# A change to a kernel

A Trainium2 kernel in Tile. Each change is traced through the code before it is run; then its result is given, and at the end why.

## The inputs

From the reference program:

~~~python
D_MODEL = 1024
BATCH = 1
SEQ = 1024
DEPTH = 2
N_MIXERS = 2
N_HEADS = 16
HEAD_DIM = D_MODEL // N_HEADS
CONV_WIDTH = 3
BRANCHES = ((128, 1), (512, 4), (2048, 16))
NUM_BUCKETS = 32
MAX_DISTANCE = 2048
D_FF = ((8 * D_MODEL // 3 + 255) // 256) * 256
EPS = 1e-6
NEG_INF = -1e30
kernel_name = "hybrid_shortconv_dilated_attn_swiglu"
_drawn_inputs = setup_inputs
def setup_inputs(seed: int = 0) -> dict:
    key = jax.random.key(seed)
    ks = jax.random.split(key, 14)
    n_conv = (DEPTH + 1) // 2
    n_attn = DEPTH // 2
    f32 = jnp.float32
    nrm = lambda k, shape, scale: jax.random.normal(k, shape, f32) * scale
    return {
        "x": nrm(ks[0], (BATCH, SEQ, D_MODEL), 1.0),
        "mix_norm": 1.0 + nrm(ks[1], (DEPTH, D_MODEL), 0.05),
        "ffn_norm": 1.0 + nrm(ks[2], (DEPTH, D_MODEL), 0.05),
        "final_norm": 1.0 + nrm(ks[3], (D_MODEL,), 0.05),
        "conv_w_in": nrm(ks[4], (n_conv, D_MODEL, 3 * D_MODEL), D_MODEL ** -0.5),
        "conv_kernel": nrm(ks[5], (n_conv, CONV_WIDTH, D_MODEL), CONV_WIDTH ** -0.5),
        "conv_w_out": nrm(ks[6], (n_conv, D_MODEL, D_MODEL), D_MODEL ** -0.5),
        "attn_w_qkv": nrm(ks[7], (n_attn, D_MODEL, 3 * D_MODEL), D_MODEL ** -0.5),
        "attn_w_out": nrm(ks[8], (n_attn, D_MODEL, D_MODEL), D_MODEL ** -0.5),
        "rel_bias": nrm(ks[9], (NUM_BUCKETS, N_HEADS), 0.2),
        "ffn_w_gate": nrm(ks[10], (DEPTH, D_MODEL, D_FF), D_MODEL ** -0.5),
        "ffn_w_up": nrm(ks[11], (DEPTH, D_MODEL, D_FF), D_MODEL ** -0.5),
        "ffn_w_down": nrm(ks[12], (DEPTH, D_FF, D_MODEL), D_FF ** -0.5),
    }
def setup_inputs(seed=0):
    import zlib
    import numpy as np
    out = dict(_drawn_inputs(seed))
    spreads = {}
    factors = {'rel_bias': 3.245}
    for name, (base, spread) in spreads.items():
        noise = np.random.default_rng([zlib.crc32(name.encode()), seed]).standard_normal(out[name].shape)
        drawn = base * np.exp(spread * noise) if base else spread * noise
        out[name] = __import__('jax').numpy.asarray(drawn.astype(out[name].dtype))
    for name, factor in factors.items():
        out[name] = (out[name] * factor).astype(out[name].dtype)
    return out
~~~

## The kernel

This version passes the check below. Parts that the changes do not touch are left out, as marked.

~~~python
import math
from contextlib import ExitStack
import numpy as np
import concourse.bass as bass
import concourse.tile as tile
from concourse import bass_isa, mybir
from concourse._compat import with_exitstack
F32 = mybir.dt.float32
F32R = mybir.dt.float32r
AF = mybir.ActivationFunctionType
ALU = mybir.AluOpType
PSUM = bass.MemoryType.PSUM
DRAM = bass.MemoryType.DRAM
S = 1024
D = 1024
DF = 2816
H = 16
KT = D // 128
FT = DF // 128
HALF = 512
NPAIR = H // 2
EPS = 1e-6
NEG = -1e30
# ... lines 24 to 29 stand in the diff
L1 = 15 * A1 + 16
L2 = 3 * A2 + 64
G0 = N1
G3 = G0 + N2
NG = G3 + 64
def t5_bucket(dist):
    exact = NBUCKET // 2
    df = np.maximum(dist, 1).astype(np.float32)
    large = exact + (np.log(df / np.float32(exact)) / np.float32(math.log(MAXDIST / exact))
                     * np.float32(NBUCKET - exact)).astype(np.int32)
    return np.where(dist < exact, dist, np.minimum(large, NBUCKET - 1))
def bucket_rows():
    oh = np.zeros((NBUCKET + 1, NG), np.float32)
    def put(col, steps, dilation, ok):
        oh[t5_bucket(np.array(steps * dilation))[()] if ok else NBUCKET, col] = 1.0
    for f in range(N1):
        e, a = f // A1 - 15, f % A1 - 7
        d = 16 * a + e
        put(N1 - 1 - f, d, 1, 0 <= d <= 128)
    for f in range(N2):
        e, a = f // A2 - 3, f % A2 - 31
        d = 4 * a + e
        put(G0 + N2 - 1 - f, d, 4, 0 <= d <= 128)
    for a in range(64):
        put(G3 + 63 - a, a, 16, True)
    return oh
def view(t, off, dims):
    return bass.AP(tensor=t.tensor, offset=t.offset + off, ap=[t.ap[0]] + [list(d) for d in dims])
@with_exitstack
def trunk(ctx: ExitStack, tc: tile.TileContext, x, gains_in, cwi, ck, cwo, wqkv, wo, relb,
          wg, wu, wd, oneh, ident, out):
    nc = tc.nc
    consts = ctx.enter_context(tc.tile_pool(name="consts", bufs=1))
    pages = ctx.enter_context(tc.tile_pool(name="pages", bufs=1))
    psum = ctx.enter_context(tc.tile_pool(name="psum", bufs=8, space=PSUM))
# ... lines 65 to 141 stand in the diff
        for i, k in enumerate(ks):
# ... lines 143 to 159 stand in the diff
    class Norm:
# ... lines 161 to 254 stand in the diff
        nc.vector.memset(rel, NEG)
        nc.gpsimd.dma_start(rel[:NBUCKET], relb)
        t = [page("t0"), page("t1")]
        for c0, c1 in ((0, 512), (512, G0), (G0, G0 + 512), (G0 + 512, NG)):
            w, g = c1 - c0, int(c0 >= G0)
            oh = half_page("oh")
            nc.gpsimd.dma_start(oh[:NBUCKET + 1, :w], oneh[:, c0:c0 + w])
            b = bank()
            nc.tensor.matmul(b[:H, :w], rel, oh[:NBUCKET + 1, :w], start=True, stop=True)
            nc.vector.tensor_copy(t[g][:H, c0 - g * G0:c1 - g * G0], b[:H, :w])
        c0 = N2 - 1 - (3 * A2 + 31 + 63)
        b2, b3 = t[1][:H, c0:c0 + 64], t[1][:H, N2:N2 + 64]
        d, m = half_page("d"), half_page("m")
        d, m = d[:H, :64], m[:H, :64]
        nc.vector.tensor_tensor(out=m, in0=b2, in1=b3, op=ALU.max)
        nc.vector.tensor_tensor(out=d, in0=b2, in1=b3, op=ALU.min)
        nc.vector.tensor_tensor(out=d, in0=d, in1=m, op=ALU.subtract)
        nc.scalar.activation(d, d, AF.Exp)
        nc.scalar.activation(d, d, AF.Ln, bias=1.0)
        nc.vector.tensor_tensor(out=b2, in0=m, in1=d, op=ALU.add)
        nc.gpsimd.dma_start(tables[:, 0:G0], t[0][:H, :G0])
        nc.gpsimd.dma_start(tables[:, G0:G3], t[1][:H, :N2])
    def load_bias(h):
        t = scope["pool"].tile([128, L1 + L2], F32, name="bias", tag="bias", bufs=2)
        base = tables.offset + h * G3
        for r4 in range(4):
            nc.sync.dma_start(t[32 * r4:32 * r4 + 32, 0:L1],
                              bass.AP(tensor=tables.tensor, offset=base + A1 * r4, ap=[[4 * A1, 4], [1, 8], [1, L1]]))
# ... lines 283 to 293 stand in the diff
        in_class = lambda t, off=0: view(t, off, [[32, 4], [128, 4], [1, 32]])
        def class_dst(t, h):
            return view(t, h * HALF, [[128, 4], [32, 4], [1, 32]])
        def to_blocks(dst, src):
            for h in range(2):
                nc.gpsimd.tensor_copy(view(dst, h * HALF, [[128, 4], [8, 16], [1, 8]]),
# ... lines 300 to 312 stand in the diff
                        nc.vector.tensor_tensor(out=class_dst(VT[p], h), in0=in_class(b),
                                                in1=in_class(norm.rstd, h * HALF), op=ALU.mult)
                        if h == 1:
                            VB[p] = page("vb")
                            to_blocks(VB[p], VT[p])
                    elif part == 1:
                        if h == 0:
                            KS[p] = page("ka", F32R), page("kb", F32R)
                        ka, kb = KS[p]
                        t = half_page("kf")
                        nc.vector.tensor_tensor(out=class_dst(t, 0), in0=in_class(b),
                                                in1=in_class(norm.rstd, h * HALF), op=ALU.mult)
                        nc.scalar.activation(ka[0:64, s], t[0:64], AF.Copy)
                        nc.scalar.activation(kb[64:128, s], t[64:128], AF.Copy)
                        nc.vector.tensor_tensor(out=ka[64:128, s], in0=t[0:64], in1=ka[0:64, s], op=ALU.subtract)
                        nc.vector.tensor_tensor(out=kb[0:64, s], in0=t[64:128], in1=kb[64:128, s], op=ALU.subtract)
                        if h == 1:
                            KB[p] = page("kba", F32R), page("kbb", F32R)
                            to_blocks(KB[p][0], ka)
                            to_blocks(KB[p][1], kb)
                    else:
                        if h == 0:
                            QS[p] = page("qa", F32R), page("qb", F32R)
                            QLO[p] = page("ql", F32R)
                        qa, qb = QS[p]
                        t = half_page("qf")
                        nc.vector.scalar_tensor_tensor(t, b, 0.125, norm.rstd[:, s], op0=ALU.mult, op1=ALU.mult)
                        for d in (0, 64):
                            nc.scalar.activation(qa[d:d + 64, s], t[0:64], AF.Copy)
                            nc.scalar.activation(qb[d:d + 64, s], t[64:128], AF.Copy)
                        nc.vector.tensor_tensor(out=QLO[p][0:64, s], in0=t[0:64], in1=qa[0:64, s], op=ALU.subtract)
                        nc.vector.tensor_tensor(out=QLO[p][64:128, s], in0=t[64:128], in1=qb[64:128, s], op=ALU.subtract)
                    yield
        def transposes(p):
            v, vb = VT.pop(p), VB.pop(p)
            for g in range(4):
                b = bank()
                for i in range(4):
                    u = 4 * g + i
                    src = (vb if u < 8 else v)[:, u % 8 * 128:u % 8 * 128 + 128]
                    nc.tensor.transpose(b[:, i * 128:(i + 1) * 128], src, eye)
                for a in range(2):
                    nc.scalar.activation(vx[:, 4 * g:4 * g + 4, 128 * a:128 * a + 64],
                                         view(b, 64 * a, [[128, 4], [1, 64]]), AF.Copy)
                yield
        def scores(p, a, st):
            ks, qs = KS[p][a], QS[p][a]
            part = slice(64 * a, 64 * a + 64)
            kb, q2 = KB[p][a], QLO[p][part]
            bias = st["bias"]
            lf, lh, ld, lp = page("lf"), half_page("lh"), page("ld"), page("lp")
            st.update(lf=lf, lh=lh, ld=ld, lp=lp)
            def mm(o, k, u, qoff, qdims):
                k = k[:, u * 128:u * 128 + 128]
                nc.tensor.matmul(o, k, view(qs, qoff, qdims), start=True, stop=False)
                nc.tensor.matmul(o, k[part], view(q2, qoff, qdims), start=False, stop=True)
            kd = [[128, 4], [1, 32]]
            for c in range(2):
                b = bank()
                for i in range(2):
                    r4 = 2 * c + i
                    mm(b[:, 256 * i:256 * i + 256], ks, r4, r4 * 32, [[512, 2], [128, 4], [1, 32]])
                for ih in range(2):
                    nc.vector.tensor_tensor(out=view(lf, ih * HALF + 64 * c, [[128, 4], [32, 2], [1, 32]]),
                                            in0=view(b, 128 * ih, [[32, 4], [256, 2], [1, 32]]),
                                            in1=view(bias, L1 + L2 - 1 - 32 * ih, [[-A2, 4], [0, 2], [-1, 32]]),
                                            op=ALU.add)
                yield
            b = bank()
            for r4 in range(4):
                mm(b[:, 128 * r4:128 * r4 + 128], ks, 4 + r4, HALF + r4 * 32, kd)
            nc.vector.tensor_tensor(out=view(lh, 0, [[128, 4], [32, 4], [1, 32]]),
                                    in0=view(b, 0, [[32, 4], [128, 4], [1, 32]]),
                                    in1=view(bias, L1 + L2 - 1, [[-A2, 4], [0, 4], [-1, 32]]), op=ALU.add)
            m = page("m")
            st["m"] = m
            nc.vector.tensor_tensor(out=m[:, HALF:], in0=lf[:, HALF:], in1=lh, op=ALU.max)
            yield
            for j in range(0, 8, 2):
                b = bank()
                for i in range(2):
                    jj = j + i
                    if jj < 7:
                        mm(b[:, 256 * i:256 * i + 256], kb, jj,
                           blk(jj), [[blk(jj + 1) - blk(jj), 2], [32, 16], [1, 8]])
                    else:
                        mm(b[:, 256:384], kb, jj, blk(jj), [[32, 16], [1, 8]])
                nc.vector.tensor_tensor(out=view(ld, blk(j), [[32, 16], [8, 2], [1, 8]]),
                                        in0=view(b, 0, [[8, 16], [256, 2], [1, 8]]),
                                        in1=view(bias, L1 - 1, [[-A1, 16], [0, 2], [-1, 8]]), op=ALU.add)
                n = 2 if j < 6 else 1
                step = blk(j + 2) - blk(j + 1) if n == 2 else 8
                nc.vector.tensor_tensor(out=view(lp, blk(j + 1), [[32, 16], [step, n], [1, 8]]),
                                        in0=view(b, 128, [[8, 16], [256, n], [1, 8]]),
                                        in1=view(bias, L1 - 1 - 8, [[-A1, 16], [0, n], [-1, 8]]), op=ALU.add)
                if j == 2:
                    nc.vector.tensor_tensor(out=m[:, :HALF], in0=lf[:, :HALF], in1=ld[:, :HALF], op=ALU.max)
                    q = lambda t: view(t, 8, [[32, 16], [1, 24]])
                    nc.vector.tensor_tensor(out=q(m), in0=q(m), in1=q(lp), op=ALU.max)
                yield
            nc.vector.tensor_tensor(out=m[:, HALF:], in0=m[:, HALF:], in1=ld[:, HALF:], op=ALU.max)
            nc.vector.tensor_tensor(out=m[:, HALF:], in0=m[:, HALF:], in1=lp[:, HALF:], op=ALU.max)
            mb = page("mb")
            st["mb"] = mb
            nc.gpsimd.partition_all_reduce(mb, m, 128, bass_isa.ReduceOp.max)
            yield
        def softmax(st):
            lf, lh, ld, lp, mb = (st[n] for n in ("lf", "lh", "ld", "lp", "mb"))
            for dst, m in ((lf, mb), (lh, mb[:, HALF:]), (ld, mb),
                           (view(lp, 8, [[32, 16], [1, 24]]), view(mb, 8, [[32, 16], [1, 24]])),
                           (lp[:, HALF:], mb[:, HALF:])):
                nc.vector.tensor_tensor(out=dst, in0=dst, in1=m, op=ALU.subtract)
                nc.scalar.activation(dst, dst, AF.Exp)
                yield
        def values(p, a, st):
            lf, lh, ld, lp = (st[n] for n in ("lf", "lh", "ld", "lp"))
            acc = [bank(), bank()]
            kd = [[128, 4], [1, 32]]
            b1 = [[32, 16], [1, 8]]
            def mm(ih, off, dims, u, rhs, first=False, last=False):
                nc.tensor.matmul(view(acc[ih], off, dims), vx[:, u, 64 * a:64 * a + 128], rhs,
                                 start=first, stop=last)
            for ih in range(2):
                for r4 in range(4):
                    mm(ih, r4 * 32, kd, 8 + r4, view(lf, ih * HALF + r4 * 32, kd), first=r4 == 0)
                    if r4 % 2:
                        yield
            for r4 in range(4):
                mm(1, r4 * 32, kd, 12 + r4, view(lh, r4 * 32, kd))
                if r4 % 2:
                    yield
            for j in range(8):
                off = (j % 4) * 8
                mm(j // 4, off, b1, j, view(ld, blk(j), b1), last=False)
                if j:
                    mm(j // 4, off, b1, j - 1, view(lp, blk(j), b1), last=j % 4 == 3)
                yield
            o, z = st["o"], st["z"]
            n0 = slice(64 * a, 64 * a + 64)
            z0 = slice(64 - 64 * a, 128 - 64 * a)
            for ih in range(2):
                s = slice(ih * HALF, (ih + 1) * HALF)
                nc.scalar.activation(z[n0, s], acc[ih][z0], AF.Copy)
# ... lines 456 to 462 stand in the diff
            yield from softmax(st[0])
            yield "gap"
            yield from softmax(st[1])
            yield from values(p, 0, st[0])
            yield from values(p, 1, st[1])
            nc.vector.reciprocal(z, z)
            nc.vector.tensor_tensor(out=o, in0=o, in1=z, op=ALU.mult)
            nc.gpsimd.dma_start(odram[p], o)
        def merge(a, b, na, nb):
            ia = ib = 0
            da = db = False
            while not (da and db):
                if not da and (db or ia * nb <= ib * na):
                    da = next(a, StopIteration) is StopIteration
                    ia += 1
# ... lines 478 to 500 stand in the diff
            X[n] = None
        run(qkv(0, first=True))
        run(transposes(0))
        for p in range(NPAIR):
            if p < NPAIR - 1:
# ... lines 506 to 550 stand in the diff
        return w.reshape(k // 128, 128, n // 128, 128).transpose(2, 1, 0, 3).reshape(n // 128, 128, k)
    def cols(v):
        return v.reshape(-1, KT, 128).transpose(2, 0, 1)
    x = i["x"][0].T.reshape(D, 2, 32, 16).transpose(0, 1, 3, 2).reshape(KT, 128, S)
    gains = np.concatenate([i["mix_norm"], i["ffn_norm"], i["final_norm"][None]], 0)
    return dict(
        x=x, gains=cols(gains),
        conv_w_in=tiles(i["conv_w_in"][0]),
        conv_kernel=i["conv_kernel"][0].reshape(3, KT, 128).transpose(2, 1, 0),
        conv_w_out=tiles(i["conv_w_out"][0]),
        attn_w_qkv=tiles(i["attn_w_qkv"][0]), attn_w_out=tiles(i["attn_w_out"][0]),
        rel_bias=i["rel_bias"],
        ffn_w_gate=np.stack([tiles(w) for w in i["ffn_w_gate"]]),
        ffn_w_up=np.stack([tiles(w) for w in i["ffn_w_up"]]),
        ffn_w_down=np.stack([tiles(w) for w in i["ffn_w_down"]]),
        one_hot=bucket_rows(), identity=np.eye(128, dtype=np.float32),
    )
def kernel(**inputs):
    import concourse.bacc as bacc
    from concourse.bass_utils import run_bass_kernel_spmd
    nc = bacc.Bacc("TRN2", target_bir_lowering=False, num_devices=1)
    arrays, aps = {}, {}
    for name, a in layouts({k: np.asarray(v) for k, v in inputs.items()}).items():
        arrays[f"in_{name}"] = np.ascontiguousarray(a)
        aps[name] = nc.dram_tensor(f"in_{name}", a.shape, mybir.dt.from_np(a.dtype), kind="ExternalInput").ap()
    out = nc.dram_tensor("out_0", (KT, 128, S), F32, kind="ExternalOutput").ap()
    with tile.TileContext(nc) as tc:
        trunk(tc, aps["x"], aps["gains"], aps["conv_w_in"], aps["conv_kernel"],
# ... lines 579 to 582 left out
    return np.ascontiguousarray(got.reshape(D, 2, 16, 32).transpose(1, 3, 2, 0).reshape(1, S, D))
~~~

## The check

Each version is built for the chip and then run in the instruction-level simulator with its race detector on. The run must end, and the outputs must be finite and agree with the reference within bounds. A version can fail by a data race, a semaphore race, a deadlock, NaN or inf, wrong values, a read of memory that it has not written, or a refusal by the build. The simulator fills memory that was never written with NaN and refuses most reads of bytes that still belong to an earlier tile. Tile gives a tile its slot at its first write; tiles of one tag take their slots in the order in which the code first writes them, while other ready work may be reordered; a deadlock over slots is found when the kernel is built.

## Change 1, to the kernel above

~~~diff
--- before.py
+++ after.py
@@ -24,6 +24,7 @@
 NBUCKET = 32
 MAXDIST = 2048
 CHUNKS = (6, 6, 5, 5)
+PAGES = 42
 A1, E1 = 23, 31
 A2, E2 = 95, 7
 N1, N2 = A1 * E1, A2 * E2
@@ -65,77 +66,112 @@
     dram = ctx.enter_context(tc.tile_pool(name="dram", bufs=1, space=DRAM))
     ctx.enter_context(tc.manual_schedule())
     def page(name, dt=F32):
-        return pages.tile([128, 1024], dt, name=name, tag="page", bufs=45)
+        return pages.tile([128, 1024], dt, name=name, tag="page", bufs=PAGES)
     scope = {}
     def half_page(name, dt=F32):
         return scope["pool"].tile([128, 512], dt, name=name, tag="half", bufs=scope["halves"])
     def bank():
         return psum.tile([128, 512], F32, name="bank", tag="bank")
+    def half(h):
+        return slice(h * HALF, (h + 1) * HALF)
     gains = consts.tile([128, 5, KT], F32)
     taps = consts.tile([128, KT, 3], F32)
     ones = consts.tile([128, 128], F32)
     eye = consts.tile([128, 128], F32)
     eps = consts.tile([128, 1], F32)
     zcol = consts.tile([128, 2, 1], F32)
-    slabs = []
-    def slab(key, src):
-        slabs.append((key, src))
+    def split(src, dst=None):
+        w = src.shape[1]
+        if dst is None:
+            if w <= HALF:
+                t = page("w", F32R)
+                dst = t[:, :w], t[:, HALF:HALF + w]
+            else:
+                dst = page("w_hi", F32R)[:, :w], page("w_lo", F32R)[:, :w]
+        hi, lo = dst
+        nc.scalar.activation(hi, src, AF.Copy)
+        nc.vector.tensor_tensor(out=lo, in0=src, in1=hi, op=ALU.subtract)
+        return hi, lo
+    raw_src, raw_tile, raw_state = [], {}, [0]
+    ops, made, op_state = [], {}, [0, 0]
+    def load_raw(upto):
+        while raw_state[0] < min(upto + 1, len(raw_src)):
+            i = raw_state[0]
+            raw_tile[i] = page("raw")
+            nc.sync.dma_start(raw_tile[i][:, :raw_src[i].shape[1]], raw_src[i])
+            raw_state[0] += 1
+    def get_raw(i, ahead=2):
+        load_raw(i + ahead)
+        return raw_tile[i]
+    def ensure(upto):
+        while op_state[0] < min(upto + 1, len(ops)):
+            made[op_state[0]] = ops[op_state[0]][1]()
+            op_state[0] += 1
+    def take(key, ahead=1):
+        i = op_state[1]
+        assert ops[i][0] == key, (ops[i][0], key)
+        ensure(i + ahead)
+        op_state[1] += 1
+        return made.pop(i)
+    def add_slab(key, src):
+        i = len(raw_src)
+        raw_src.append(src)
+        ops.append((key, lambda: split(get_raw(i)[:, :src.shape[1]])))
+    def add_pair(u, src0, src1):
+        i = len(raw_src)
+        raw_src.extend((src0, src1))
+        t = {}
+        def combo(a, b, op):
+            c = half_page("combo")
+            nc.vector.tensor_tensor(out=c, in0=a, in1=b, op=op)
+            return c
+        a11 = lambda: get_raw(i)[:, :HALF]
+        a12 = lambda: get_raw(i)[:, HALF:]
+        a21 = lambda: get_raw(i + 1)[:, :HALF]
+        a22 = lambda: get_raw(i + 1)[:, HALF:]
+        def s2():
+            t["s1"] = combo(a21(), a22(), ALU.add)
+            t["s2"] = combo(t["s1"], a11(), ALU.subtract)
+            return split(t["s2"])
+        make = {
+            1: lambda: split(a11()), 2: lambda: split(a12()), 6: s2, 5: lambda: split(t.pop("s1")),
+            7: lambda: split(combo(a11(), a21(), ALU.subtract)), 4: lambda: split(a22()),
+            3: lambda: split(combo(a12(), t.pop("s2"), ALU.subtract)),
+        }
+        return {m: (("m", u, m), f) for m, f in make.items()}
     for j in range(KT):
         for part in (1, 2, 0):
-            slab(("ci", j, part), cwi[part * KT + j])
+            add_slab(("ci", j, part), cwi[part * KT + j])
         if j % 4 == 3:
             for n in range(KT):
-                slab(("co", j // 4, n), cwo[n][:, (j - 3) * 128:(j + 1) * 128])
+                add_slab(("co", j // 4, n), cwo[n][:, (j - 3) * 128:(j + 1) * 128])
+    def ffn_order():
+        order = [(0, 1), (0, 2), (1, 1), (1, 2)]
+        for u in range(FT):
+            order += [(u, 6), (u, 5), (u, 7)]
+            if 1 <= u < FT - 1:
+                order += [(u + 1, 1), (u + 1, 2)]
+            order += [(u, 4), (u, 3)]
+        return order
     def ffn_slabs(i):
+        units = []
+        for u in range(FT):
+            w = (wg, wu)[u % 2][i]
+            units.append(add_pair((i, u), w[u - u % 2], w[u - u % 2 + 1]))
+        ops.extend(units[u][m] for u, m in ffn_order())
         f0 = 0
         for c, nf in enumerate(CHUNKS):
-            for f in range(f0, f0 + nf):
-                slab(("g", i, f), wg[i, f])
-                slab(("u", i, f), wu[i, f])
             for n in range(KT):
-                slab(("d", i, c, n), wd[i, n][:, f0 * 128:(f0 + nf) * 128])
+                add_slab(("d", i, c, n), wd[i, n][:, f0 * 128:(f0 + nf) * 128])
             f0 += nf
     ffn_slabs(0)
     for p in range(NPAIR):
         for part in (2, 1, 0):
-            slab(("qkv", p, part), wqkv[part * KT + p])
+            add_slab(("qkv", p, part), wqkv[part * KT + p])
     for g in range(2):
         for n in range(KT):
-            slab(("ao", g, n), wo[n][:, g * 512:(g + 1) * 512])
+            add_slab(("ao", g, n), wo[n][:, g * 512:(g + 1) * 512])
     ffn_slabs(1)
-    raws, ready = {}, {}
-    state = {"raw": 0, "prep": 0, "use": 0}
-    AHEAD_RAW, AHEAD = 3, 1
-    def load_raw():
-        i = state["raw"]
-        if i >= len(slabs):
-            return
-        key, src = slabs[i]
-        raws[i] = page("raw")
-        nc.sync.dma_start(raws[i][:, :src.shape[1]], src)
-        state["raw"] += 1
-    def split(raw, w, name):
-        hi, lo = page(name + "_hi", F32R), page(name + "_lo", F32R)
-        nc.scalar.activation(hi[:, :w], raw[:, :w], AF.Copy)
-        nc.vector.tensor_tensor(out=lo[:, :w], in0=raw[:, :w], in1=hi[:, :w], op=ALU.subtract)
-        return hi, lo
-    def prep():
-        i = state["prep"]
-        if i >= len(slabs):
-            return
-        while state["raw"] <= min(i, len(slabs) - 1):
-            load_raw()
-        ready[i] = split(raws.pop(i), slabs[i][1].shape[1], "w")
-        state["prep"] += 1
-    def weights(key):
-        i = state["use"]
-        assert slabs[i][0] == key, (slabs[i][0], key)
-        while state["prep"] <= min(i + AHEAD, len(slabs) - 1):
-            prep()
-        while state["raw"] < min(i + AHEAD_RAW + 1, len(slabs)):
-            load_raw()
-        state["use"] += 1
-        return ready.pop(i)
     def product(w, ks, acts, banks):
         whi, wlo = w
         n = len(ks)
@@ -143,17 +179,24 @@
             ahi, alo = acts[k]
             a = slice(i * 128, (i + 1) * 128)
             first, last = i == 0, i == n - 1
-            for h in banks:
-                s = slice(h * HALF, (h + 1) * HALF)
-                nc.tensor.matmul(banks[h], whi[:, a], ahi[:, s], start=first, stop=False)
-                nc.tensor.matmul(banks[h], whi[:, a], alo[:, s], start=False, stop=False)
-                nc.tensor.matmul(banks[h], wlo[:, a], ahi[:, s], start=False, stop=last)
+            for (c0, c1), b in banks.items():
+                s = slice(c0, c1)
+                b = b[:, :c1 - c0]
+                nc.tensor.matmul(b, whi[:, a], ahi[:, s], start=first, stop=False)
+                nc.tensor.matmul(b, whi[:, a], alo[:, s], start=False, stop=False)
+                nc.tensor.matmul(b, wlo[:, a], ahi[:, s], start=False, stop=last)
             yield
-    def run(gen):
-        for _ in gen:
+    def run(*gens):
+        for _ in zip(*gens):
             pass
+        for g in gens:
+            for _ in g:
+                pass
+    HALVES = ((0, HALF), (HALF, S))
+    def two_banks():
+        return {c: bank() for c in HALVES}
     def both(w, ks, acts):
-        banks = {0: bank(), 1: bank()}
+        banks = two_banks()
         run(product(w, ks, acts, banks))
         return banks
     X = [None] * KT
@@ -161,94 +204,251 @@
         def __init__(self, gi):
             self.g = gi
             self.h = {}
+            self.acc = self.rstd = None
+        def gain(self, k):
+            return gains[:, self.g, k:k + 1]
+        def square(self, k, c0=0, c1=S):
+            s = slice(c0, c1)
+            if self.acc is None:
+                self.acc = page("acc")
+                self.rstd = page("rstd")
+            if k == 0:
+                nc.scalar.activation(self.acc[:, s], X[k][:, s], AF.Square)
+            else:
+                sq = page("sq")
+                nc.scalar.activation(sq[:, s], X[k][:, s], AF.Square)
+                nc.vector.tensor_tensor(out=self.acc[:, s], in0=self.acc[:, s], in1=sq[:, s], op=ALU.add)
         def add(self, k):
-            g = gains[:, self.g, k:k + 1]
             hi, lo = page("h_hi", F32R), page("h_lo", F32R)
-            nc.scalar.activation(hi, X[k], AF.Identity, scale=g)
-            nc.vector.scalar_tensor_tensor(lo, X[k], g, hi, op0=ALU.mult, op1=ALU.subtract)
+            nc.scalar.activation(hi, X[k], AF.Identity, scale=self.gain(k))
+            nc.vector.scalar_tensor_tensor(lo, X[k], self.gain(k), hi, op0=ALU.mult, op1=ALU.subtract)
             self.h[k] = (hi, lo)
             self.square(k)
-        def square(self, k):
-            if k == 0:
-                self.acc = page("acc")
-                nc.scalar.activation(self.acc, X[k], AF.Square)
-            else:
-                sq = page("sq")
-                nc.scalar.activation(sq, X[k], AF.Square)
-                nc.vector.tensor_tensor(out=self.acc, in0=self.acc, in1=sq, op=ALU.add)
-        def stats(self):
-            self.rstd = rstd = page("rstd")
-            for h in range(2):
-                s = slice(h * HALF, (h + 1) * HALF)
-                b = bank()
-                nc.tensor.matmul(b, ones, self.acc[:, s], start=True, stop=True)
-                nc.scalar.activation(rstd[:, s], b, AF.Sqrt, scale=1.0 / D, bias=eps)
-                nc.vector.reciprocal(rstd[:, s], rstd[:, s])
+        def stats(self, c0, c1):
+            w = c1 - c0
+            nt = w // 128
+            b = bank()
+            for t in range(nt):
+                nc.tensor.matmul(b[:, t:t + 1], self.acc[:, c0 + 128 * t:c0 + 128 * t + 128], ones[:, 0:1],
+                                 start=True, stop=True)
+            r = consts.tile([128, 4], F32, name="r", tag="r", bufs=2)
+            nc.scalar.activation(r[:, :nt], b[:, :nt], AF.Sqrt, scale=1.0 / D, bias=eps)
+            nc.vector.reciprocal(r[:, :nt], r[:, :nt])
+            diag = half_page("diag")
+            nc.vector.tensor_tensor(out=view(diag, 0, [[128, nt], [1, 128]]), in0=view(eye, 0, [[0, nt], [1, 128]]),
+                                    in1=view(r, 0, [[1, nt], [0, 128]]), op=ALU.mult)
+            b = bank()
+            nc.tensor.matmul(b[:, :w], ones, diag[:, :w], start=True, stop=True)
+            nc.scalar.activation(self.rstd[:, c0:c1], b[:, :w], AF.Copy)
+        def all_stats(self):
+            for c in HALVES:
+                self.stats(*c)
     def add_to_x(n, banks):
-        for h in banks:
-            s = slice(h * HALF, (h + 1) * HALF)
-            nc.vector.tensor_tensor(out=X[n][:, s], in0=X[n][:, s], in1=banks[h], op=ALU.add)
-    def split_half(hi, lo, s, src):
-        nc.scalar.activation(hi[:, s], src, AF.Copy)
-        nc.vector.tensor_tensor(out=lo[:, s], in0=src, in1=hi[:, s], op=ALU.subtract)
-    def conv(norm, after):
+        for (c0, c1), b in banks.items():
+            nc.vector.tensor_tensor(out=X[n][:, c0:c1], in0=X[n][:, c0:c1], in1=b[:, :c1 - c0], op=ALU.add)
+    def conv(norm, group1):
         z = {}
         for j in range(KT):
             groups = [page("groups") for h in range(2)]
-            pc = both(weights(("ci", j, 1)), range(KT), norm.h)
             if j == 0:
-                norm.stats()
-            pu = both(weights(("ci", j, 2)), range(KT), norm.h)
-            for h in range(2):
-                s = slice(h * HALF, (h + 1) * HALF)
+                pc, pu = two_banks(), two_banks()
+                run(product(take(("ci", j, 1)), range(KT), norm.h, pc),
+                    product(take(("ci", j, 2)), range(KT), norm.h, pu))
+                norm.all_stats()
+            else:
+                pc = both(take(("ci", j, 1)), range(KT), norm.h)
+                pu = both(take(("ci", j, 2)), range(KT), norm.h)
+            for h, k in enumerate(HALVES):
+                s = half(h)
                 c, u = half_page("c"), half_page("u")
-                nc.vector.tensor_tensor(out=c, in0=pc[h], in1=norm.rstd[:, s], op=ALU.mult)
-                nc.vector.tensor_tensor(out=u, in0=pu[h], in1=norm.rstd[:, s], op=ALU.mult)
+                nc.vector.tensor_tensor(out=c, in0=pc[k], in1=norm.rstd[:, s], op=ALU.mult)
+                nc.vector.tensor_tensor(out=u, in0=pu[k], in1=norm.rstd[:, s], op=ALU.mult)
                 nc.vector.tensor_tensor(out=groups[h][:, 64:576], in0=c, in1=u, op=ALU.mult)
                 pad = lambda t, off, n: view(t, off, [[32, 2], [1, n]])
                 nc.gpsimd.tensor_copy(pad(groups[h], 1, 31), pad(groups[h], 512, 31))
                 nc.gpsimd.tensor_copy(pad(groups[h], 0, 1), pad(groups[0], 543, 1) if h else zcol)
-            pb = both(weights(("ci", j, 0)), range(KT), norm.h)
-            zhi, zlo = page("z_hi", F32R), page("z_lo", F32R)
-            z[j] = (zhi, zlo)
-            for h in range(2):
-                s = slice(h * HALF, (h + 1) * HALF)
+            pb = both(take(("ci", j, 0)), range(KT), norm.h)
+            z[j] = page("z_hi", F32R), page("z_lo", F32R)
+            for h, k in enumerate(HALVES):
+                s = half(h)
                 y, b = half_page("y"), half_page("b")
                 tap = lambda w: groups[h][:, 32 * w:32 * w + 512]
                 nc.vector.tensor_scalar(y, tap(0), taps[:, j, 0:1], None, op0=ALU.mult)
                 nc.vector.scalar_tensor_tensor(y, tap(1), taps[:, j, 1:2], y, op0=ALU.mult, op1=ALU.add)
                 nc.vector.scalar_tensor_tensor(y, tap(2), taps[:, j, 2:3], y, op0=ALU.mult, op1=ALU.add)
-                nc.vector.tensor_tensor(out=b, in0=pb[h], in1=norm.rstd[:, s], op=ALU.mult)
+                nc.vector.tensor_tensor(out=b, in0=pb[k], in1=norm.rstd[:, s], op=ALU.mult)
                 nc.vector.tensor_tensor(out=y, in0=y, in1=b, op=ALU.mult)
-                split_half(zhi, zlo, s, y)
-            if j % 4 == 3:
+                split(y, [t[:, s] for t in z[j]])
+            if j == 3:
                 for n in range(KT):
-                    add_to_x(n, both(weights(("co", j // 4, n)), range(j - 3, j + 1), z))
-                    if j == KT - 1:
+                    add_to_x(n, both(take(("co", 0, n)), range(4), z))
+        group1("co", range(4, 8), z)
+    class Swiglu:
+        def __init__(self, i, norm):
+            self.i, self.norm = i, norm
+            self.b = {m: [None] * 4 for m in range(1, 8)}
+            self.f = {}
+        def col(self, m, j, h, k, free=False):
+            x, s = X[4 * j + k], half(h)
+            t = half_page("hcol")
+            nc.vector.scalar_tensor_tensor(t, x[:, s], self.norm.gain(4 * j + k), self.norm.rstd[:, s],
+                                           op0=ALU.mult, op1=ALU.mult)
+            if m:
+                self.b[m][k] = self.split(t)
+            return t
+        def split(self, t):
+            p = page("b", F32R)
+            return split(t, (p[:, :HALF], p[:, HALF:]))
+        def first_half(self):
+            for k in range(4):
+                self.f[k] = self.col(1, 0, 0, k)
+                yield
+            for k in range(4):
+                self.col(2, 1, 0, k)
+                yield
+        def second_half(self):
+            sub = lambda eng, out, a, b: eng.tensor_tensor(out=out, in0=a, in1=b, op=ALU.subtract)
+            rest = {5: [], 7: [], 4: [], 3: []}
+            for k in range(4):
+                b11, b12, b22 = self.f.pop(k), self.col(0, 0, 1, k), self.col(0, 1, 1, k)
+                t2 = half_page("t2")
+                sub(nc.vector, b11, b12, b11)
+                sub(nc.vector, t2, b22, b11)
+                self.b[6][k] = self.split(t2)
+                sub(nc.gpsimd, b12, b22, b12)
+                hi, lo = self.b[2][k]
+                sub(nc.gpsimd, t2, hi, t2)
+                nc.gpsimd.tensor_tensor(out=t2, in0=t2, in1=lo, op=ALU.add)
+                for m, t in ((5, b11), (7, b12), (4, t2), (3, b22)):
+                    rest[m].append(t)
+            for m in (5, 7, 4, 3):
+                for k in range(4):
+                    self.b[m][k] = self.split(rest[m][k])
+        def mm(self, u, m, b, start=False):
+            hi, lo = take(("m", (self.i, u), m), 3)
+            for k in range(4):
+                bhi, blo = self.b[m][k]
+                a = slice(k * 128, k * 128 + 128)
+                nc.tensor.matmul(b, hi[:, a], bhi, start=start and k == 0, stop=False, skip_group_check=True)
+                nc.tensor.matmul(b, hi[:, a], blo, start=False, stop=False, skip_group_check=True)
+                nc.tensor.matmul(b, lo[:, a], bhi, start=False, stop=k == 3, skip_group_check=True)
+        def hidden(self, filled):
+            st, gate = {}, {}
+            def out(u, c, v):
+                if u % 2 == 0:
+                    g = half_page("gate") if v.tensor.name in banks else v
+                    nc.scalar.activation(g, v, AF.Silu)
+                    gate[c] = g
+                    return
+                g = gate.pop(c)
+                nc.vector.tensor_tensor(out=g, in0=v, in1=g, op=ALU.mult)
+                nc.gpsimd.dma_start(hid_dram[self.i][u - 1 + c[0]][:, half(c[1])], g)
+            def save(b):
+                t = half_page("part")
+                nc.scalar.activation(t, b, AF.Copy)
+                return t
+            def add(t, b):
+                nc.vector.tensor_tensor(out=t, in0=t, in1=b, op=ALU.add)
+                return t
+            banks = set()
+            def new_bank():
+                b = bank()
+                banks.add(b.tensor.name)
+                return b
+            for n, (u, m) in enumerate(ffn_order()):
+                d = st.setdefault(u, {})
+                if m == 1:
+                    d["p"] = new_bank()
+                    self.mm(u, 1, d["p"], True)
+                    d["u1"] = save(d["p"])
+                elif m == 2:
+                    q = new_bank()
+                    self.mm(u, 2, q, True)
+                    out(u, (0, 0), add(d.pop("u1"), q))
+                elif m == 6:
+                    self.mm(u, 6, d["p"])
+                    d["u2"] = save(d["p"])
+                elif m == 5:
+                    d["r"] = new_bank()
+                    self.mm(u, 5, d["r"], True)
+                elif m == 7:
+                    self.mm(u, 7, d["p"])
+                    out(u, (1, 1), add(save(d["p"]), d["r"]))
+                elif m == 4:
+                    self.mm(u, 4, d["p"])
+                    out(u, (1, 0), d.pop("p"))
+                else:
+                    self.mm(u, 3, d["r"])
+                    out(u, (0, 1), add(d.pop("u2"), d.pop("r")))
+                filled(n)
+        def load(self, f, hid):
+            t = page("hin")
+            nc.sync.dma_start(t, hid_dram[self.i][f])
+            hid[f] = split(t)
+        def run(self, early, after, final=None):
+            def filled(n):
+                if n == 0:
+                    early()
+                if n == 3:
+                    self.second_half()
+                    X[:] = [None] * KT
+            self.hidden(filled)
+            hid = {}
+            for f in range(CHUNKS[0]):
+                self.load(f, hid)
+            for n in range(KT):
+                if X[n] is None:
+                    X[n] = page("x")
+                    nc.sync.dma_start(X[n], spill[n])
+            f0 = 0
+            for c, nf in enumerate(CHUNKS):
+                last = c == len(CHUNKS) - 1
+                nxt = {}
+                ks = range(f0, f0 + nf)
+                if last and final:
+                    final(("d", self.i, c), ks, hid)
+                    break
+                for n in range(KT):
+                    add_to_x(n, both(take(("d", self.i, c, n)), ks, hid))
+                    if last:
                         after(n)
-    def ffn(i, norm, after):
-        f0 = 0
-        for c, nf in enumerate(CHUNKS):
-            hid = {}
-            for f in range(f0, f0 + nf):
-                pg = both(weights(("g", i, f)), range(KT), norm.h)
-                if f == 0:
-                    norm.stats()
-                pu = both(weights(("u", i, f)), range(KT), norm.h)
-                hid[f] = page("f_hi", F32R), page("f_lo", F32R)
-                for h in range(2):
-                    s = slice(h * HALF, (h + 1) * HALF)
-                    a, u = half_page("a"), half_page("u")
-                    nc.vector.tensor_tensor(out=a, in0=pg[h], in1=norm.rstd[:, s], op=ALU.mult)
-                    nc.scalar.activation(a, a, AF.Silu)
-                    nc.vector.tensor_tensor(out=u, in0=pu[h], in1=norm.rstd[:, s], op=ALU.mult)
-                    nc.vector.tensor_tensor(out=u, in0=a, in1=u, op=ALU.mult)
-                    split_half(*hid[f], s, u)
+                    elif n < CHUNKS[c + 1]:
+                        self.load(f0 + nf + n, nxt)
+                hid = nxt
+                f0 += nf
+    def by_columns(key, ks, acts, pieces, each, between):
+        w = {}
+        for i, piece in enumerate(pieces):
             for n in range(KT):
-                add_to_x(n, both(weights(("d", i, c, n)), range(f0, f0 + nf), hid))
-                if c == len(CHUNKS) - 1:
-                    after(n)
-            f0 += nf
+                if i == 0:
+                    w[n] = take(key + (n,))
+                banks = {piece: bank()}
+                run(product(w[n], ks, acts, banks))
+                add_to_x(n, banks)
+                each(n, piece)
+                between(i, n)
+    spill = [dram.tile([128, 1024], F32, name=f"spill{n}") for n in range(KT)]
+    hid_dram = [[dram.tile([128, 1024], F32, name=f"hid{i}_{f}") for f in range(FT)] for i in range(2)]
+    def into_ffn(i, norm):
+        sw = Swiglu(i, norm)
+        def group1(key, ks, acts):
+            pre = []
+            def between(j, n):
+                if j == 1 and n == 1:
+                    norm.stats(0, HALF)
+                    pre.append(sw.first_half())
+                if pre:
+                    next(pre[0], None)
+                    next(pre[0], None) if n > 4 else None
+                if j == 1:
+                    nc.gpsimd.dma_start(spill[n], X[n])
+                    if n == 5:
+                        ensure(op_state[1] + 2)
+            by_columns((key, 1), ks, acts, HALVES, lambda n, c: norm.square(n, *c), between)
+            run(pre[0])
+        def early():
+            norm.stats(HALF, S)
+        return sw, group1, early
     tables = dram.tile([H, G3], F32, name="tables")
     def bias_tables():
         rel = consts.tile([NBUCKET + 1, H], F32, name="rel")
@@ -283,11 +483,10 @@
         nc.sync.dma_start(t[:, L1:L1 + L2], bass.AP(tensor=tables.tensor, offset=base + G0,
                                                     ap=[[A2, 4], [1, 32], [1, L2]]))
         return t
-    spill = [dram.tile([128, 1024], F32, name=f"spill{n}") for n in range(KT)]
     odram = [dram.tile([128, 1024], F32, name=f"odram{n}") for n in range(NPAIR)]
     def blk(j):
         return (j // 4) * HALF + (j % 4) * 8
-    def attention(norm, after):
+    def attention(norm, group1):
         KS, KB, QS, QLO, VT, VB = {}, {}, {}, {}, {}, {}
         vx = scope["pool"].tile([128, 16, 192], F32, name="vx", tag="vx", bufs=1)
         nc.vector.memset(vx[:, :, 64:128], 1.0)
@@ -300,13 +499,13 @@
                                       view(src, h * HALF, [[8, 4], [32, 16], [1, 8]]))
         def qkv(p, first=False):
             for part in (2, 1, 0):
-                w = weights(("qkv", p, part))
+                w = take(("qkv", p, part))
                 for h in range(2):
-                    s = slice(h * HALF, (h + 1) * HALF)
+                    s = half(h)
                     b = bank()
-                    yield from product(w, range(KT), norm.h, {h: b})
+                    yield from product(w, range(KT), norm.h, {HALVES[h]: b})
                     if first and part == 2 and h == 0:
-                        norm.stats()
+                        norm.all_stats()
                     if part == 2:
                         if h == 0:
                             VT[p] = page("vt")
@@ -456,7 +655,7 @@
                 nc.scalar.activation(o[n0, s], acc[ih][n0], AF.Copy)
             yield
         def heads(p):
-            o, z = page("o"), page("z")
+            o, z = (scope["pool"].tile([128, 1024], F32, name=n, tag=n, bufs=1) for n in "oz")
             st = [dict(bias=load_bias(2 * p + a), o=o, z=z) for a in range(2)]
             yield from scores(p, 0, st[0])
             yield from scores(p, 1, st[1])
@@ -478,23 +677,23 @@
                 else:
                     db = next(b, StopIteration) is StopIteration
                     ib += 1
-        def out_product(g, ps, wait):
+        def attended(ps):
             acts = {}
             for p in ps:
                 t = page("oin")
                 nc.sync.dma_start(t, odram[p])
-                acts[p] = split(t, 1024, "o")
+                acts[p] = split(t)
+            return acts
+        def out_product(g, ps):
+            acts = attended(ps)
             for n in range(KT):
-                w = weights(("ao", g, n))
-                if X[n] is None:
-                    X[n] = page("x")
-                    nc.sync.dma_start(X[n], spill[n])
-                for h in range(2):
+                w = take(("ao", g, n))
+                X[n] = page("x")
+                nc.sync.dma_start(X[n], spill[n])
+                for c in HALVES:
                     b = bank()
-                    yield from product(w, ps, acts, {h: b})
-                    add_to_x(n, {h: b})
-                if g == 1:
-                    after(n)
+                    yield from product(w, ps, acts, {c: b})
+                    add_to_x(n, {c: b})
         bias_tables()
         for n in range(KT):
             nc.gpsimd.dma_start(spill[n], X[n])
@@ -506,45 +705,55 @@
                 merge(qkv(p + 1), heads(p), 54, 50)
                 run(transposes(p + 1))
             else:
-                merge(out_product(0, range(0, 4), True), heads(p), 64, 50)
-        run(out_product(1, range(4, 8), False))
+                merge(out_product(0, range(0, 4)), heads(p), 64, 50)
+        group1("ao", range(4, 8), attended(range(4, 8)))
+    nc.scalar.dma_start(gains, gains_in)
+    load_raw(0)
     for n in range(KT):
         X[n] = page("x")
-    nc.sync.dma_start(X[0], x[0])
-    load_raw()
-    nc.gpsimd.dma_start(gains, gains_in)
-    for n in range(1, KT):
         nc.sync.dma_start(X[n], x[n])
-    load_raw()
+        if n == 1:
+            load_raw(1)
+    load_raw(2)
     nc.gpsimd.dma_start(taps, ck)
     nc.gpsimd.dma_start(eye, ident)
     nc.vector.memset(ones, 1.0)
     nc.vector.memset(eps, EPS)
     nc.vector.memset(zcol, 0.0)
-    norm = Norm(0)
-    for n in range(KT):
-        norm.add(n)
-    nxt = Norm(2)
     with tc.tile_pool(name="first", bufs=1) as scope["pool"]:
-        scope["halves"] = 8
-        conv(norm, nxt.add)
-        norm, nxt = nxt, Norm(1)
-        ffn(0, norm, nxt.add)
-    norm, nxt = nxt, Norm(3)
+        scope["halves"] = 18
+        norm = Norm(0)
+        ensure(0)
+        for n in range(KT):
+            norm.add(n)
+            if n == 1:
+                ensure(1)
+        sw, group1, early = into_ffn(0, Norm(2))
+        conv(norm, group1)
+        norm = Norm(1)
+        sw.run(early, norm.add)
     with tc.tile_pool(name="second", bufs=1) as scope["pool"]:
         scope["halves"] = 4
-        attention(norm, nxt.add)
-    norm, nxt = nxt, Norm(4)
+        sw, group1, early = into_ffn(1, Norm(3))
+        attention(norm, group1)
     with tc.tile_pool(name="third", bufs=1) as scope["pool"]:
-        scope["halves"] = 8
-        ffn(1, norm, nxt.square)
-    nxt.stats()
-    for n in range(KT):
-        for h in range(2):
-            s = slice(h * HALF, (h + 1) * HALF)
-            nc.vector.scalar_tensor_tensor(X[n][:, s], X[n][:, s], gains[:, 4, n:n + 1], nxt.rstd[:, s],
-                                           op0=ALU.mult, op1=ALU.mult)
-        nc.sync.dma_start(out[n], X[n])
+        scope["halves"] = 18
+        norm = Norm(4)
+        def final(key, ks, hid):
+            pieces = ((0, HALF), (HALF, 768), (768, S))
+            def finish(i):
+                norm.stats(*pieces[i])
+                s = slice(*pieces[i])
+                for n in range(KT):
+                    nc.vector.scalar_tensor_tensor(X[n][:, s], X[n][:, s], norm.gain(n), norm.rstd[:, s],
+                                                   op0=ALU.mult, op1=ALU.mult)
+                    nc.sync.dma_start(out[n][:, s], X[n][:, s])
+            def between(i, n):
+                if i and n == 1:
+                    finish(i - 1)
+            by_columns(key, ks, hid, pieces, lambda n, c: norm.square(n, *c), between)
+            finish(len(pieces) - 1)
+        sw.run(early, None, final)
 def layouts(i):
     def tiles(w):
         k, n = w.shape
~~~

### Trace

1. Hunks in order.
- `PAGES = 42`: tag "page" goes from 45 to 42 slots.
- Helpers: `split` packs hi/lo into one page when `w <= HALF`. `take`/`ensure`/`get_raw` replace `weights`. `add_pair` builds seven Winograd weight operands, with `combo` tiles of tag "half". FFN operand order comes from `ffn_order`.
- `product`: banks keyed by column range; `run` zips generators.
- `Norm.stats`: one-column matmuls, `r`, `diag`, a broadcast matmul. New `Swiglu`, `by_columns`, `into_ffn`, DRAM `hid_dram`, `spill` moved up.
- `attention` takes `group1`; `o`, `z` become own tags in pool "second".
- Main: halves 18/4/18; `into_ffn(1, Norm(3))` is used inside pool "second"; the final norm runs in three column pieces.

2. SBUF. Pools "first"/"third": 42×4096 = 172032, plus 18×2048 = 36864, gives 208896. The old total was 45×4096 + 8×2048 = 200704. Pool "second": L1 = 361, L2 = 349, bias 2×2840 = 5680; vx 16×192×4 = 12288; halves 8192; new `o`, `z` 8192; sum 34352, plus pages 206384. The old sum was 184320 + 26160 = 210480 and it built. Both new totals are below 210480; `r` adds two slots of 16 bytes before padding. Space closes.

3. Algebra. b1 = B11, b2 = B21, b3 = B22, b5 = B12−B11, b6 = B22−b5, b7 = B22−B12, b4 = `hi - t2 + lo` = B21−T2. Bank p: P1, then +P6 (u2), +P7 (U3), +P4' (C21 = U3 − A22(T2−B21)). `save(p)+r` = U3+P5 = C22. r = P5+P3, plus u2 = C12. u1+q = C11. The index `u - 1 + c[0]` for u = 1 gives tiles 0 and 1, which match `w[0]`, `w[1]`. The values are consistent.

4. PSUM flags. `mm(u, 6, d["p"])` has no start and adds onto bits set by `mm(u,1,…,True)` in the same full bank. In `stats` each one-column matmul has `start=True, stop=True`. The Trainium skill, PSUM — Partial Sum Buffer, states that such a matmul clears bits but not data, so columns 0..3 all survive. Open banks in `hidden`: p(u), r(u), p(u+1), q, at most 4 of 8. In conv at j = 0: 4 banks plus 2 for stats.

5. Can the half tiles opened in pool "second" fit in 4 slots? `group1("ao", …)` runs there with `scope["halves"] = 4`. At `j == 1, n == 1`: `diag` is read by a matmul and freed. `next(pre[0])` is called once for n = 1..4, writing `self.f[0..3] = self.col(1, 0, 0, k)`, four "hcol" tiles. At n = 5, `self.col(2, 1, 0, 0)` writes a fifth "hcol".

6. When are `f[0..3]` freed? Their last readers are in `second_half`: `sub(nc.vector, b11, b12, b11)`, `sub(nc.vector, t2, b22, b11)` and then `self.split(rest[5][k])`. `second_half` is called from `filled(3)` in `sw.run`, inside pool "third". The first write to `b11` needs `b12`, which needs `rstd[:, HALF:]` from `early()`, called at `filled(0)`. So all four slots are held past the fifth tile's first write.

7. Can the fifth tile wait? It makes `self.b[2][0]`. That is read by `mm(u=0, m=2)` at n = 1 of `ffn_order`, and in `second_half` by `hi, lo = self.b[2][0]`, which feeds `t2` for m = 4. A slot is freed by `split(rest[5][0])`. That needs `b12` of k = 0, a pool-"third" tile, and page `b[5][0]`. Pages of one tag are first written in code order. Page `b[2][0]` is written by the code before page `b[6][0]` and page `b[5][0]`. So `b[5][0]` waits on `b[2][0]`, which waits on the fifth "hcol", which waits for a slot freed only by the write of `b[5][k]`. The cycle is closed on every schedule.

8. Pool lifetime. The same `f` tiles are allocated from pool "second" and are read and written after its `with` block ends. Pool "third" (36864 bytes) cannot sit beside "second" (34352): 172032 + 71216 = 243248, above the 224 KiB per partition that the Trainium skill, SBUF — State Buffer, gives. Pool "third" tiles therefore need bytes of "second", which `f` still holds. This is a second cycle of the same kind. How the builder treats use of a tile after its pool has closed is not shown, and the Trainium skill does not say. A refusal at that point is possible. The slot shortage of step 5 comes earlier in program order.

9. Does pool "first" (18 halves) fail earlier? `second_half` in FFN 0 holds `f` 4, and per k `b12`, `b22`, `t2`, giving 16, until the final splits. At that time `u1` is popped for u = 0 and 1. The gate tiles for c = (0,0) are freed by `out(1,(0,0))` and its DMA. `take(…, 3)` at n = 1 makes op 4, (0,6): `s1`, `s2`. n = 2 splits `s1`, its last reader. n = 3 makes and frees the m = 7 combo. `s2` stays until (0,3). The total is 16 + 1 = 17 ≤ 18. In the steady loop about two `combo` tiles, the gates, `u2` and one part tile are live, far below 18.

10. Pages in FFN 0. At `group1("co")`: X 8, z[4..7] 8, w 8 packed, b[1], b[2] 8, acc/rstd 2, raws about 4, three prepared operands: about 41, plus a transient `sq`. The w pages free one by one in the second piece and z frees at n = 7. In `second_half`: b 8 + 20 = 28, X 8 freed as columns are made, rstd, raws 5, operands 4; the 16 late splits come after all X reads. This is tight but shows no certain cycle. Any fault here would also be a slot deadlock.

11. Remaining reads. `spill[n]` is written at `j == 1` after `add_to_x(n, …)` of the second half, before the reload in `run`. `hid_dram[i][f]` gets both halves from the four `out` calls of the odd unit. `ensure(op_state[1] + 2)` in pool "second" makes ops (0,1), (0,2), (1,1), which use no half tile. The GpSimd subtractions have SBUF operands only.

12. Weighing. Step 7 gives a slot cycle on tag "half" in pool "second" that holds on every schedule and is found when the kernel is built. Step 8 gives either the same deadlock or a builder refusal, which is possible but rests on unseen behaviour. The arithmetic and the space sums close. The forecast is a deadlock reported by the build.

Verdict before the run: it deadlocks (chance of passing: 4 in 100).

### Result

The version deadlocked.

~~~text
DeadlockException: Deadlock detected!
Tile hcol_11685 (needed by I-11686, InstTensorScalarPtr from kernel.py::294) is waiting for a slot of tag 'half' of pool 'second' (bufs=4); all of that tag's slots are held by hcol_11593, hcol_11616, hcol_11639, hcol_11662.
If the tiles on a line above must be live at the same time, raise bufs= for their tag or give some of them another tag.
  line 786, in kernel: with tile.TileContext(nc) as tc:
~~~

## Trying a fix

Steps 5 to 8 found this: hcol_11593, hcol_11616, hcol_11639 and hcol_11662 are f[0..3], holding all four slots of pool 'second', and hcol_11685 is the fifth. Recomputing B11 from X and rstd in second_half also ends the crossing into pool "third".

~~~diff
--- before.py
+++ after.py
@@ -288,5 +288,4 @@
             self.i, self.norm = i, norm
             self.b = {m: [None] * 4 for m in range(1, 8)}
-            self.f = {}
         def col(self, m, j, h, k, free=False):
             x, s = X[4 * j + k], half(h)
@@ -302,5 +301,5 @@
         def first_half(self):
             for k in range(4):
-                self.f[k] = self.col(1, 0, 0, k)
+                self.col(1, 0, 0, k)
                 yield
             for k in range(4):
@@ -311,5 +310,5 @@
             rest = {5: [], 7: [], 4: [], 3: []}
             for k in range(4):
-                b11, b12, b22 = self.f.pop(k), self.col(0, 0, 1, k), self.col(0, 1, 1, k)
+                b11, b12, b22 = (self.col(0, *jh, k) for jh in ((0, 0), (0, 1), (1, 1)))
                 t2 = half_page("t2")
                 sub(nc.vector, b11, b12, b11)
~~~

Each hcol of first_half is now freed by its own split, so four slots suffice. In second_half X and both halves of rstd are still live, and B11 gets the same value. The half tiles there still number 16, plus s2, at most 17 of 18. No page is added. The remaining risk is a second fault in FFN 1 that this deadlock hid: the 42 pages, or values never yet compared. Chance of passing: 77 in 100.

The patched version passed the check.

The run confirms that freeing each B11 tile of `first_half` and computing it again in `second_half` cures the fault, and that it hid no second fault which the check finds, though the patched version was not run on a chip. It keeps the change whole and gives up only the reuse of four tiles, for four more `scalar_tensor_tensor` instructions per FFN. Holding B11 in tag "page" would be another place, at four of its 42 slots, untried.

## Why change 1 failed

The rule that decides the case is that tiles of one tag that are live together need as many `bufs`. It comes from the message; the count of five comes from the code.

Before the change there was no `Swiglu`: no half tile was kept from `attention` for the FFN. FFN 0 keeps the same four tiles, but in pool "first" with 18 slots, and that pool stays open through `second_half`.

On a chip. The build stops while the instructions are being ordered, so no program exists and nothing reaches a chip.

The trace in hindsight. Steps 5 to 7 decided it, with the count of held tiles and the cycle through page order.

Step 6 is false in "The first write to `b11` needs `b12`". `col` writes it first, and `sub(nc.vector, b11, b12, b11)` is the second write.

Step 11 is off in one detail: the last `take` of the first column piece looks one operand ahead and has already made (0,1), so `ensure(op_state[1] + 2)` makes only (0,2) and (1,1). None of the three uses a half tile.

Step 8 rested on unseen builder behaviour. The patched version no longer carries `f` across the pools, so its run does not test that point. It does settle that the 42 pages of step 10 suffice, that 18 halves are enough, and that the algebra of step 3 gives values within bounds.

To carry over. When a change moves work into another pool's `with` block, or makes a generator keep tiles for a later phase, count the tiles of each tag live at once against that tag's `bufs` in that pool. Find where each held tile is last read.
